# A change to a kernel

A Trainium2 kernel in Tile for eight cores. Each change is traced through the code before it is run; then its result is given, and at the end why.

## The inputs

From the reference program:

~~~python
D_MODEL = 2048
BATCH = 1
SEQ = 256
DEPTH = 2
N_MIXERS = 2
NORM_EPS = 1e-6
SSD_EXPAND = 2
SSD_D_INNER = SSD_EXPAND * D_MODEL
SSD_HEAD_DIM = 64
SSD_N_HEADS = SSD_D_INNER // SSD_HEAD_DIM
SSD_N_GROUPS = 8
SSD_HEADS_PER_GROUP = SSD_N_HEADS // SSD_N_GROUPS
SSD_D_STATE = 128
SSD_CONV_WIDTH = 4
SSD_CHUNK = 128
SSD_CONV_DIM = SSD_D_INNER + 2 * SSD_N_GROUPS * SSD_D_STATE
SSD_IN_DIM = SSD_D_INNER + SSD_CONV_DIM + SSD_N_HEADS
DA_N_HEADS = 16
DA_HEAD_DIM = D_MODEL // DA_N_HEADS // 2
DA_V_DIM = 2 * DA_HEAD_DIM
Q_BLOCK = 128
D_FF = -(-8 * D_MODEL // (3 * 256)) * 256
kernel_name = "hybrid_ssd_diffattn_sandwich"
_drawn_inputs = setup_float32
def setup_float32(seed: int = 0) -> dict:
    key = jax.random.key(0)
    ks = jax.random.split(key, 24)
    n_ssd = (DEPTH + 1) // 2
    n_att = DEPTH // 2
    f32 = jnp.float32
    def nrm(k, shape, scale):
        return jax.random.normal(k, shape, f32) * scale
    def gain(k, shape):
        return 1.0 + 0.02 * jax.random.normal(k, shape, f32)
    dt = jnp.exp(jax.random.uniform(ks[12], (n_ssd, SSD_N_HEADS), f32)
                 * (math.log(0.1) - math.log(0.001)) + math.log(0.001))
    return {
        "x": jax.random.normal(ks[0], (BATCH, SEQ, D_MODEL), f32),
        "norm_mix_pre": gain(ks[1], (DEPTH, D_MODEL)),
        "norm_mix_post": gain(ks[2], (DEPTH, D_MODEL)),
        "norm_ffn_pre": gain(ks[3], (DEPTH, D_MODEL)),
        "norm_ffn_post": gain(ks[4], (DEPTH, D_MODEL)),
        "ffn_w_gate": nrm(ks[5], (DEPTH, D_MODEL, D_FF), D_MODEL ** -0.5),
        "ffn_w_up": nrm(ks[6], (DEPTH, D_MODEL, D_FF), D_MODEL ** -0.5),
        "ffn_w_down": nrm(ks[7], (DEPTH, D_FF, D_MODEL), D_FF ** -0.5),
        "ssd_w_in": nrm(ks[8], (n_ssd, D_MODEL, SSD_IN_DIM), D_MODEL ** -0.5),
        "ssd_conv_w": nrm(ks[9], (n_ssd, SSD_CONV_WIDTH, SSD_CONV_DIM), SSD_CONV_WIDTH ** -0.5),
        "ssd_conv_b": nrm(ks[10], (n_ssd, SSD_CONV_DIM), 0.02),
        "ssd_dt_bias": dt + jnp.log(-jnp.expm1(-dt)),
        "ssd_a_log": jnp.log(jax.random.uniform(ks[11], (n_ssd, SSD_N_HEADS), f32, 1.0, 16.0)),
        "ssd_d": gain(ks[13], (n_ssd, SSD_N_HEADS)),
        "ssd_norm": gain(ks[14], (n_ssd, SSD_D_INNER)),
        "ssd_w_out": nrm(ks[15], (n_ssd, SSD_D_INNER, D_MODEL), SSD_D_INNER ** -0.5),
        "da_w_qkv": nrm(ks[16], (n_att, D_MODEL, 3 * D_MODEL), D_MODEL ** -0.5),
        "da_lambda_q1": nrm(ks[17], (n_att, DA_HEAD_DIM), 0.1),
        "da_lambda_k1": nrm(ks[18], (n_att, DA_HEAD_DIM), 0.1),
        "da_lambda_q2": nrm(ks[19], (n_att, DA_HEAD_DIM), 0.1),
        "da_lambda_k2": nrm(ks[20], (n_att, DA_HEAD_DIM), 0.1),
        "da_subln": gain(ks[21], (n_att, DA_V_DIM)),
        "da_w_out": nrm(ks[22], (n_att, D_MODEL, D_MODEL), D_MODEL ** -0.5),
    }
def setup_float32(seed=0):
    import zlib
    import numpy as np
    out = dict(_drawn_inputs(seed))
    spreads = {}
    factors = {'norm_ffn_post': 3.293,
     'ssd_d': 10.078,
     'da_lambda_k1': 11.421,
     'da_lambda_q2': 4.13,
     'da_lambda_k2': 6.134,
     'da_subln': 40.672}
    for name, (base, spread) in spreads.items():
        noise = np.random.default_rng([zlib.crc32(name.encode()), seed]).standard_normal(out[name].shape)
        drawn = base * np.exp(spread * noise) if base else spread * noise
        out[name] = __import__('jax').numpy.asarray(drawn.astype(out[name].dtype))
    for name, factor in factors.items():
        out[name] = (out[name] * factor).astype(out[name].dtype)
    return out
def setup_inputs():
    return {k: jnp.asarray(v).astype(jnp.bfloat16) for k, v in setup_float32(0).items()}
~~~

## The kernel

This version passes the check below. Parts that the changes do not touch are left out, as marked.

~~~python
import math
import numpy as np
import ml_dtypes
import concourse.tile as tile
import concourse.bass as bass
from concourse import mybir
BF = mybir.dt.bfloat16
F32 = mybir.dt.float32
I32 = mybir.dt.int32
ACTF = mybir.ActivationFunctionType
ALU = mybir.AluOpType
AX = mybir.AxisListType
GROUPS = [list(range(8))]
CORES = ("core_a", "core_b", "hbm")
EPS = 1e-6
KT = 16
FF = 704
def input_shard_spec():
    return {
        "ffn_w_gate": (None, None, CORES),
        "ffn_w_up": (None, None, CORES),
        "ffn_w_down": (None, CORES, None),
        "ssd_w_out": (None, CORES, None),
        "da_w_out": (None, CORES, None),
    }
def _consts():
    i = np.arange(128)
    ident = np.eye(128)
    tri = (i[:, None] <= i[None, :]).astype(np.float32)
    strict = (i[:, None] > i[None, :]).astype(np.float32)
    neg = np.where(i[None, :] <= i[:, None], 0.0, -1e30)
    grp = ((i[:, None] % 32) // 8 == np.arange(32)[None, :] // 8).astype(np.float32) / 2048
    e0 = np.zeros((128, 128))
    e0[0, :] = 1.0
    same = (i[:, None] % 64 // 4 == i[None, :] % 64 // 4).astype(np.float32) / 2048
    return np.concatenate([ident, tri, strict, neg, e0, grp, same], axis=1).astype(ml_dtypes.bfloat16)
def kernel(tc, ins, outs):
    nc = tc.nc
    V, S, P, T, SP = nc.vector, nc.scalar, nc.gpsimd, nc.tensor, nc.sync
# ... lines 40 to 43 left out
    with ExitStack() as st:
        sb = st.enter_context(tc.sbuf_pool(name="sb", bufs=1))
        wk = st.enter_context(tc.sbuf_pool(name="wk", bufs=1))
        wk2 = st.enter_context(tc.sbuf_pool(name="wk2", bufs=2))
        p1_guard = tc.sbuf_pool(name="p1", bufs=1)
        p1 = p1_guard.__enter__()
        ps = st.enter_context(tc.psum_pool(name="ps", bufs=8))
        def psum(dtype=F32, name="p"):
            return ps.tile([128, 512 if dtype == F32 else 1024], dtype, tag="p", name=name)
        ET = mybir.EngineType
        st.enter_context(tc.manual_schedule(engines={ET.PE, ET.Activation, ET.DVE, ET.Pool, ET.SP}))
        weight_dmas = []
        SYNC = mybir.DependencyInfo(mybir.DependencyClass.Sync, mybir.DependencyReason.DATA)
        def wdma(out, in_, depth=None, gate=None):
            i = SP.dma_start(out=out, in_=in_)
            if gate is not None:
                tc.add_manual_dep(i.ins, gate.ins.name, SYNC, reason="pace loads")
            if depth is not None and len(weight_dmas) >= depth:
                tc.add_manual_dep(i.ins, weight_dmas[-depth].ins.name, SYNC, reason="pace loads")
            weight_dmas.append(i)
        x_in = ins["x"]
        xin = [wk.tile([128, 2048], BF, tag=f"partial{h}", name=f"xin{h}") for h in range(2)]
        cst = sb.tile([128, 800], BF, name="cst")
        S.dma_start(out=cst[:], in_=cst_d[:, :])
        ident, tri, strict = cst[:, 0:128], cst[:, 128:256], cst[:, 256:384]
        neg4 = cst[:, 384:512]
        e0 = cst[:, 512:640]
        grp = cst[:, 640:672]
        rowsn = p1.tile([16, 128], BF, name="rowsn")
        S.dma_start(out=rowsn[:], in_=ins["norm_mix_pre"][0].rearrange("(k p) -> k p", p=128))
# ... lines 74 to 76 left out
        win = sb.tile([128, KT, 1288], BF, tag="big1", name="win")
        def load_win(ch, s0, half):
            wdma(win[:, ch * 2:ch * 2 + 2, s0:s0 + 512],
                 w_in[0, ch * 256:ch * 256 + 256, bass.ds(pid * 512 + 4096 * half, 512)].rearrange("(k p) c -> p k c", p=128))
# ... lines 81 to 93 left out
        rows = p1.tile([64, 128], BF, name="rows")
        V.memset(rows[:], 0.0)
        cw, cb = ins["ssd_conv_w"], ins["ssd_conv_b"]
        brow = p1.tile([128, 512], BF, name="brow")
# ... lines 98 to 103 left out
        wout = p1.tile([128, 4, 2048], BF, name="wout")
# ... lines 105 to 108 left out
        def load_wd(i, j0, j1, gate=None):
            if i not in wds:
                wds[i] = sb.tile([128, 6, 2048], BF, tag="wd", name=f"wd{i}")
            for j in range(j0, j1):
                n = 128 if j < 5 else 64
                wdma(wds[i][0:n, j, :], ins["ffn_w_down"][i, j * 128:j * 128 + n, :], 3, gate if j == j0 else None)
            return wds[i]
        gu0a = sb.tile([128, KT, 768], BF, tag="big2a", name="gu0a")
        gu0b = sb.tile([128, KT, 640], BF, tag="big2b", name="gu0b")
        ffw = {0: [(gu0a[:], gu0b[:]), None], 1: [None, None]}
        def load_gu(i, part, c0, c1, gate=None):
            t = ffw[i][0][part]
            for ch in range(c0, c1):
                if part == 0:
                    lst = [("ffn_w_gate", 0, 0, 384, 4), ("ffn_w_up", 384, 0, 384, 4)]
                else:
                    lst = [("ffn_w_gate", 0, 384, 320, 4), ("ffn_w_up", 384, 384, 256, 4)]
                    if ch % 2 == 0:
                        lst.append(("ffn_w_up", 320, 640, 64, 8))
                for nm, d0, s0, n, nk in lst:
                    wdma(t[:, ch * 4:ch * 4 + nk, d0:d0 + n],
                         ins[nm][i, ch * 512:ch * 512 + nk * 128, s0:s0 + n].rearrange("(k p) c -> p k c", p=128), 3, gate)
                    gate = None
        load_gu(0, 0, 0, 3)
        def gu_w(i, j, u, kt):
            if j < 3:
                return ffw[i][0][0][:, kt, u * 384 + j * 128:u * 384 + j * 128 + 128]
            c = 256 if j == 5 else u * 384 + (j - 3) * 128
            return ffw[i][0][1][:, kt, c:c + 128]
        def run(g, n=1):
            for _ in range(n):
                while True:
                    v = next(g, "end")
                    if v == "end":
                        return
                    if v is None:
                        break
        def half(g, n=1):
            for _ in range(n):
                next(g, "end")
        def weave(*gs):
            gs = list(gs)
            while gs:
                for g in list(gs):
                    if next(g, "end") != 0:
                        gs.remove(g)
        same = sb.tile([128, 128], F32, name="same")
        wz = sb.tile([128, 512], BF, name="wz")
        V.memset(wz[:], 0.0)
        mhalf = sb.tile([128, 2], F32, name="mhalf")
        V.memset(mhalf[:], -0.5)
        def warm(n):
            for _ in range(n):
                T.matmul(psum(name="pw")[:], lhsT=wz[:, 0:128], rhs=wz[:], start=True, stop=True)
        def rsqrt_steps(mean, w, tag, add_eps=True):
            if add_eps:
                v = wk2.tile([128, w], F32, tag=f"rq_v{tag}", name="rq_v")
                V.tensor_scalar(v[:], mean, EPS, None, ALU.add)
                mean = v[:]
                yield 0
            y = wk2.tile([128, w], F32, tag=f"rq_y{tag}", name="rq_y")
            P.tensor_tensor(y[:], mean, mhalf[:, 0:w], ALU.pow)
            yield 0
            return y
        def rsqrt(*args):
            g = rsqrt_steps(*args)
            while True:
                try:
                    next(g)
                except StopIteration as e:
                    return e.value
        def reduce_scatter(h, partial, red=None, u=None):
            if red is None:
                red = wk.tile([128, 256], BF, tag=f"red{h}", name="red")
            us = (0, 1) if u is None else (u,)
            dst = [red[v * 64:v * 64 + 64, :] for v in us]
            src = [partial[:, v * 1024:(v + 1) * 1024] for v in us]
            with tc.collective(replica_groups=GROUPS, shared_outs=dst, shared_ins=src, sems=1, stream=f"h{h}") as cc:
                (recv,) = cc.sems
                inc = sum(cc.remote_dma_broadcast_einops(d, p, remote_sem=recv, reduce="R (S t) (c f) -> S (t c) f", op=ALU.add, sizes={"S": 8, "c": 4})
                          for d, p in zip(dst, src))
                cc.wait_inc(recv, inc, acquire=dst, acquire_for_writing=src)
            return red
        stats = [None, None]
        emark = [None]
        def new_stats(h):
            stats[h] = wk2.tile([128, 4], F32, tag=f"st{h}", name="st")
            jk = wk.tile([128, 256], BF, tag="st_j3", name="st_j")
            S.activation(jk[:], xres[h][:], ACTF.Square, accum_out=stats[h][:, 3:4])
        def post_norm(h, red, wpost, last=False):
            st = stats[h]
            mw = wk.tile([128, 256], F32, tag=f"mw{h}", name="mw")
            V.tensor_tensor(mw[:], red[:], wpost[:], ALU.mult)
            jk = wk.tile([128, 256], BF, tag="st_j0", name="st_j")
            marks[h] = S.activation(jk[:], red[:], ACTF.Square, accum_out=st[:, 0:1])
            yield 0
            if not last:
                jk = wk.tile([128, 256], F32, tag="st_j1", name="st_j")
                V.scalar_tensor_tensor(jk[:], mw[:], 2.0, xres[h][:], ALU.mult, ALU.mult, accum_out=st[:, 1:2])
                jk = wk.tile([128, 256], BF, tag="st_j2", name="st_j")
                S.activation(jk[:], mw[:], ACTF.Square, accum_out=st[:, 2:3])
                yield 0
            sums = psum(name="sums")
# ... lines 212 to 217 left out
            else:
                v0 = wk2.tile([128, 1], F32, tag="ex_v0", name="ex_v0")
                V.tensor_scalar(v0[:], sums[:, 0:1], EPS, None, ALU.add)
                r1 = wk2.tile([128, 1], F32, tag="rq_ya", name="rq_y")
                P.tensor_tensor(r1[:], v0[:], mhalf[:, 0:1], ALU.pow)
                ri = wk2.tile([128, 1], F32, tag="ex_ri", name="ex_ri")
                V.reciprocal(ri[:], v0[:])
                s1 = wk2.tile([128, 2], F32, tag="ex_s1", name="ex_s1")
                V.tensor_scalar(s1[:, 1:2], sums[:, 3:4], EPS, None, ALU.add)
                V.tensor_copy(out=s1[:, 0:1], in_=sums[:, 1:2])
                u = wk2.tile([128, 1], F32, tag="ex_u", name="ex_u")
                V.scalar_tensor_tensor(u[:], sums[:, 2:3], ri[:, 0:1], s1[:, 1:2], ALU.mult, ALU.add)
                yield 0
                v = wk2.tile([128, 1], F32, tag="ex_v", name="ex_v")
                V.scalar_tensor_tensor(v[:], s1[:, 0:1], r1[:, 0:1], u[:], ALU.mult, ALU.add)
                r2 = wk2.tile([128, 1], F32, tag="rq_yb", name="rq_y")
                P.tensor_tensor(r2[:], v[:], mhalf[:, 0:1], ALU.pow)
            xn = wk2.tile([128, 256], BF if last else F32, tag=f"xb{h}" if last else f"xn{h}", bufs=1 if last else 2, name="xn")
            V.scalar_tensor_tensor(xn[:], mw[:], r1[:, 0:1], xres[h][:], ALU.mult, ALU.add)
            xres[h] = xn
            return r2
# ... lines 239 to 241 left out
        def exchange(h, red, wpost, wpre, act=False):
            r2 = yield from post_norm(h, red, wpost)
            yield
            hh = wk.tile([128, 256], BF, tag=f"hh{h}", name="hh")
            V.scalar_tensor_tensor(hh[:], xres[h][:], r2[:, 0:1], wpre[:], ALU.mult, ALU.mult)
            yield
            pt = psum(BF, name="pt")
            for f in range(2):
                T.transpose(pt[:, f * 128:(f + 1) * 128], hh[:, f * 128:(f + 1) * 128], ident)
            hl = wk.tile([128, 16, 16], BF, tag=f"hl{h}", name="hl")
            hl_o, hl_i = hl[:].rearrange("p (g c) t -> p g c t", g=4), pt[:, 0:256].rearrange("p (g t c) -> p g c t", g=4, c=4)
            if act:
                hmark[h] = S.activation(hl_o, hl_i, ACTF.Copy)
            else:
                hmark[h] = V.tensor_copy(out=hl_o, in_=hl_i)
            ev = wk.tile([128, 8, 16, 16], BF, tag=f"ev{h}", bufs=1, name="ev")
            ev3 = ev[:].rearrange("p r k t -> p r (k t)")
            with tc.collective(replica_groups=GROUPS, shared_outs=[ev3], sems=1, stream=f"h{h}") as cc:
                (recv,) = cc.sems
                inc = cc.remote_dma_broadcast_einops(ev3, hl[:].rearrange("p k t -> p (k t)"), remote_sem=recv, repeat="R p f -> S p R f")
                cc.wait_inc(recv, inc, acquire=[ev3])
            f = lambda kt: ev[:, :, (kt % 2 * 2 + kt // 8) * 4 + kt // 2 % 4, :]
            hcur[h] = f
            new_stats(h)
        def o3(ap):
            return ap.rearrange("p (r t) -> p r t", r=8)
        def new_partial(h):
            return wk.tile([128, 2048], BF, tag=f"partial{h}", bufs=1, name="partial")
        def outproj_n(partial, n, lhs, wt, scale=None):
            nj = len(lhs)
            po = psum(name="po")
            for j in range(nj):
                T.matmul(po[:], lhsT=lhs[j], rhs=wt[:, j, n * 512:(n + 1) * 512], start=(j == 0), stop=(j == nj - 1))
            emark[0] = S.activation(partial[:, n * 512:(n + 1) * 512], po[:], ACTF.Copy, scale=1.0 if scale is None else scale)
        def outproj(h, lhs, wt, scale=None):
            partial = new_partial(h)
            if h == 1:
                for n in range(4):
                    outproj_n(partial, n, lhs, wt, scale)
                return partial
            po = [psum(name="po") for _ in range(4)]
            for j0 in (0, 2):
                for n in range(4):
                    for j in (j0, j0 + 1):
                        T.matmul(po[n][:], lhsT=lhs[j], rhs=wt[:, j, n * 512:(n + 1) * 512], start=j == 0, stop=j == 3)
            for n in range(4):
                emark[0] = S.activation(partial[:, n * 512:(n + 1) * 512], po[n][:], ACTF.Copy, scale=scale)
            return partial
        hT0 = [None, None]
        vec = sb.tile([128, 64], F32, name="vec")
        vecn = sb.tile([128, 16], F32, name="vecn")
        def init_norm(h):
            hT = wk.tile([128, KT, 128], BF, tag=f"ev{h}", bufs=1, name=f"hT0{h}")
            hT0[h] = hT
            ssq = wk2.tile([128, 2], F32, tag="ssq", name="ssq")
            jk = hT[:, 0:8, :].rearrange("p a b -> p (a b)")
            jk2 = hT[:, 8:16, :].rearrange("p a b -> p (a b)")
            S.activation(jk, xin[h][:, 0:1024], ACTF.Square, scale=2048.0 ** -0.5, accum_out=ssq[:, 0:1])
            V.scalar_tensor_tensor(jk2, xin[h][:, 1024:2048], 1.0 / 2048, xin[h][:, 1024:2048], ALU.mult, ALU.mult, accum_out=ssq[:, 1:2])
            sst = wk2.tile([128, 1], F32, tag="sst", name="sst")
            V.tensor_tensor(sst[:], ssq[:, 0:1], ssq[:, 1:2], ALU.add)
            r0 = rsqrt(sst[:], 1, "i")
            xs = xin[h]
            for q in range(4):
                if q % 2 == 0:
                    V.tensor_scalar(xs[:, q * 512:(q + 1) * 512], xin[h][:, q * 512:(q + 1) * 512], r0[:, 0:1], None, ALU.mult)
                else:
                    S.activation(xs[:, q * 512:(q + 1) * 512], xin[h][:, q * 512:(q + 1) * 512], ACTF.Copy, scale=r0[:, 0:1])
            yield
            for q in range(4):
                pt = psum(BF, name="ptx")
                for k in range(4):
                    T.transpose(pt[:, k * 128:(k + 1) * 128], xs[:, (q * 4 + k) * 128:(q * 4 + k + 1) * 128], ident)
                if h == 0 and q == 0:
                    pr = psum(BF, name="prow")
                    T.transpose(pr[:, 0:16], rowsn[:], ident[0:16, 0:16])
                    V.tensor_copy(out=vecn[:], in_=pr[:, 0:16])
                V.tensor_tensor(hT[:, q * 4:q * 4 + 4, :], pt[:, 0:512].rearrange("p (k t) -> p k t", k=4),
                                vecn[:, q * 4:q * 4 + 4].unsqueeze(2).to_broadcast([128, 4, 128]), ALU.mult)
        U = p1.tile([128, 6, 260], BF, name="U")
        inp = [None, None]
        def in_xbc(h):
# ... lines 324 to 326 left out
            for kt in range(KT):
                s0, s1 = kt == 0, kt == KT - 1
                rhs = hT0[h][:, kt, :]
                for j in range(4):
                    T.matmul(pux[:, j * 128:(j + 1) * 128], lhsT=win[:, kt, j * 128:(j + 1) * 128], rhs=rhs, start=s0 and j == 0, stop=s1, skip_group_check=True)
                for j in range(2):
                    T.matmul(pub[:, j * 128:(j + 1) * 128], lhsT=win[:, kt, 1024 + j * 128:1152 + j * 128], rhs=rhs, start=s0 and j == 0, stop=s1, skip_group_check=True)
                T.matmul(pub[:, 256:264], lhsT=rhs, rhs=win[:, kt, 1280:1288], start=False, stop=s1, skip_group_check=True)
                yield
        def in_z(h):
            pz = psum(name="pz")
            inp[h][2] = pz
            for kt in range(KT):
                T.matmul(pz[:], lhsT=hT0[h][:, kt, :], rhs=win[:, kt, 512:1024], start=kt == 0, stop=kt == KT - 1)
                yield
        warm(22)
        nA, nB = init_norm(0), init_norm(1)
        xA, xB, zA, zB = in_xbc(0), in_xbc(1), in_z(0), in_z(1)
# ... lines 345 to 348 left out
        hp = sb.tile([128, 3, 8], BF, name="hp")
# ... lines 350 to 356 left out
        pr = psum(BF, name="prow")
        T.transpose(pr[:, 0:64], rows[:], ident[0:64, 0:64])
        V.tensor_copy(out=vec[:], in_=pr[:, 0:64])
        vecf = p1.tile([128, 4], F32, name="vecf")
        V.tensor_copy(out=vecf[:], in_=pr[:, 30:34])
        V.tensor_copy(out=same[:], in_=cst[:, 672:800])
        diag = p1.tile([128, 6, 4, 128], BF, name="diag")
        for j in range(6):
            for k in range(4):
                col = k * 4 + j if j < 4 else 16 + (j - 4) * 4 + k
                (V if j < 3 else P).tensor_scalar(diag[:, j, k, :], ident, vec[:, col:col + 1], 1.0, ALU.mult, ALU.mult)
        V.memset(U[:, :, 0:3], 0.0)
        aneg = sb.tile([128, 8], F32, name="aneg")
        S.activation(aneg[:], hp[:, 1, :], ACTF.Exp)
        V.tensor_scalar(aneg[:], aneg[:], -1.0, None, ALU.mult)
        drep = p1.tile([128, 8, 64], BF, name="drep")
        P.tensor_copy(out=drep[:], in_=hp[:, 2, :].unsqueeze(2).to_broadcast([128, 8, 64]))
        lv = sb.tile([128, 4, 64], BF, name="lv")
# ... lines 375 to 377 left out
        for h in range(2):
            t = sb.tile([128, 256], BF, name=f"xres{h}")
# ... lines 380 to 384 left out
        def load_wrep(*norms):
            for nm, i in norms:
                t = sb.tile([128, 256], BF, name=f"wr_{nm}{i}")
                for u in range(2):
                    P.dma_start(out=t[u * 64:u * 64 + 64, :],
                                in_=ins[nm][i:i + 1, u * 1024:(u + 1) * 1024].rearrange("o (c f) -> o c f", c=4).to_broadcast([16, 4, 256]))
                wrep[nm, i] = t
        load_wrep(("norm_mix_post", 0), ("norm_ffn_pre", 0))
        lsum = sb.tile([128, 2], F32, name="lsum")
        ljk = sb.tile([128, 2, 64], F32, name="ljk")
        lex = sb.tile([128, 2], F32, name="lex")
        lam_init = 0.8 - 0.6 * math.exp(-0.3 * 1)
        nlam = sb.tile([128, 1], F32, name="nlam")
        subs = sb.tile([128, 1], F32, name="subs")
        def lam_consts():
            for j in range(2):
                V.scalar_tensor_tensor(ljk[:, j, :], lv[:, 2 * j, :], 1.0, lv[:, 2 * j + 1, :], ALU.mult, ALU.mult, accum_out=lsum[:, j:j + 1])
            yield
            S.activation(lex[:], lsum[:], ACTF.Exp)
            yield
            V.tensor_tensor(nlam[:], lex[:, 1:2], lex[:, 0:1], ALU.subtract)
            V.tensor_scalar(nlam[:], nlam[:], -lam_init, None, ALU.add)
            V.tensor_scalar(subs[:], vec[:, 50:51], 1.0 - lam_init, None, ALU.mult)
        state = p1.tile([128, 512], BF, name="state")
        red = [None, None]
        def ssd(h):
            pux, pub, _ = inp[h]
            off = 3 + 128 * h
            dt = sb.tile([128, 8], F32, name=f"dt{h}")
            V.tensor_tensor(dt[:], pub[:, 256:264], hp[:, 0, :], ALU.add)
            V.tensor_copy(out=U[:, 4:6, off:off + 128], in_=pub[:, 0:256].rearrange("p (j t) -> p j t", j=2))
            dtv = wk2.tile([128, 8], F32, tag="dtv", name="dtv")
            S.activation(dtv[:], dt[:], ACTF.Softplus)
            S.activation(U[:, 0:4, off:off + 128], pux[:].rearrange("p (j t) -> p j t", j=4), ACTF.Copy)
            da = wk2.tile([128, 8], F32, tag="da", name="da")
            V.tensor_tensor(da[:], dtv[:], aneg[:], ALU.mult)
            dah = wk2.tile([128, 8], BF, tag="dah", name="dah")
            V.tensor_copy(out=dah[:], in_=da[:])
            dal = wk2.tile([128, 8], BF, tag="dal", name="dal")
            V.tensor_tensor(dal[:], da[:], dah[:], ALU.subtract)
            dahf = wk2.tile([128, 8], F32, tag="dahf", name="dahf")
            V.tensor_copy(out=dahf[:], in_=dah[:])
            dalf = wk2.tile([128, 8], F32, tag="dalf", name="dalf")
            V.tensor_copy(out=dalf[:], in_=dal[:])
            rh = p1.tile([128, 8, 128], BF, tag="rh", name="rh")
            rl = p1.tile([128, 8, 128], BF, tag="rl", name="rl")
# ... lines 431 to 436 left out
            for j in range(2):
                for k in range(4):
                    T.matmul(pbc[:, j * 128:(j + 1) * 128], lhsT=diag[:, 4 + j, k, :], rhs=U[:, 4 + j, off + k:off + k + 128],
                             start=(k == 0), stop=(k == 3), skip_group_check=True)
            pxc = psum(name="pxc")
            T.matmul(pxc[:], lhsT=e0, rhs=brow[:], start=True, stop=False, skip_group_check=True)
            for j in range(4):
                for k in range(4):
                    T.matmul(pxc[:, j * 128:(j + 1) * 128], lhsT=U[:, j, off + k:off + k + 128], rhs=diag[:, j, k, :],
                             start=False, stop=(k == 3), skip_group_check=True)
            yield
            pg = []
            pcb = psum(name="pcb")
            sm = strict if h == 0 else tri
            T.matmul(pcb[:, 128:136], lhsT=sm, rhs=dah[:], start=True, stop=False, skip_group_check=True)
            T.matmul(pcb[:, 128:136], lhsT=sm, rhs=dal[:], start=False, stop=True, skip_group_check=True)
            for g in range(2):
                p_ = psum(name="pg")
# ... lines 455 to 457 left out
            bc = p1.tile([128, 2, 128], BF, tag="bc", name="bc")
            for j in range(2):
                S.activation(bc[:, j, :], pbc[:, j * 128:(j + 1) * 128], ACTF.Silu, bias=vec[:, 28 + j:29 + j])
            xs = p1.tile([128, 8, 64], BF, tag="xsil", name="xsil")
            emark[0] = S.activation(xs[:].rearrange("p a b -> p (a b)"), pxc[:], ACTF.Silu)
            xdt = p1.tile([128, 8, 64], BF, tag="xdt", name="xdt")
            V.tensor_tensor(xdt[:], xs[:], dtv[:].unsqueeze(2).to_broadcast([128, 8, 64]), ALU.mult)
            dx = p1.tile([128, 8, 64], BF, tag="dx", name="dx")
            V.tensor_tensor(dx[:], xs[:], drep[:], ALU.mult)
            yield 0
            T.matmul(pcb[:, 0:128], lhsT=bc[:, 0, :], rhs=bc[:, 1, :], start=False, stop=True, skip_group_check=True)
            dec = wk2.tile([128, 8], F32, tag="dec", name="dec")
            S.activation(dec[:], pcb[:, 128:136], ACTF.Exp)
            ee = p1.tile([128, 8, 128], BF, tag="ee", name="ee")
# ... lines 472 to 474 left out
            zs = p1.tile([128, 512], BF, tag="zs", name="zs")
# ... lines 476 to 478 left out
            if h == 0:
                T.transpose(pbt[:, 0:128], bc[:, 0, :], ident)
            else:
                pyo = psum(name="pyo")
                T.matmul(pyo[:], lhsT=bc[:, 1, :], rhs=state[:], start=True, stop=True)
            cbm = p1.tile([128, 128], BF, tag="cbm", name="cbm")
# ... lines 485 to 489 left out
            if h == 1:
                yo = p1.tile([128, 8, 64], BF, tag="yo", name="yo")
                V.tensor_tensor(yo[:], pyo[:].rearrange("p (a b) -> p a b", a=8), dec[:].unsqueeze(2).to_broadcast([128, 8, 64]), ALU.mult)
            else:
                bt = p1.tile([128, 128], BF, tag="bt", name="bt")
                V.tensor_copy(out=bt[:], in_=pbt[:, 0:128])
                xw = p1.tile([128, 8, 64], BF, tag="xw", name="xw")
                V.tensor_tensor(xw[:], xdt[:], dec[:].unsqueeze(2).to_broadcast([128, 8, 64]), ALU.mult)
            yield
            py = psum(name="py")
            T.matmul(py[:], lhsT=ident, rhs=dx[:].rearrange("p a b -> p (a b)"), start=True, stop=False, skip_group_check=True)
            for i in range(8):
                T.matmul(py[:, i * 64:(i + 1) * 64], lhsT=mt[:, i, :], rhs=xdt[:, i, :], start=False, stop=True, skip_group_check=True)
            if h == 1:
                T.matmul(py[:], lhsT=ident, rhs=yo[:].rearrange("p a b -> p (a b)"), start=False, stop=True, skip_group_check=True)
            if h == 0:
                pst = psum(name="pst")
                T.matmul(pst[:], lhsT=bt[:], rhs=xw[:].rearrange("p a b -> p (a b)"), start=True, stop=True)
                S.activation(state[:], pst[:], ACTF.Copy)
            yield 0
            if h == 1:
                S.activation(zs[:], inp[h][2][:], ACTF.Silu)
            yield 0
            g = p1.tile([128, 512], BF, tag="g", name="g")
            V.tensor_tensor(g[:], py[:], zs[:], ALU.mult)
            yield 0
            gj = p1.tile([128, 512], BF, tag="gj", name="gj")
            gs = wk2.tile([128, 1], F32, tag="gs", name="gs")
            def gsq():
                S.activation(gj[:], g[:], ACTF.Square, scale=512.0 ** -0.5, accum_out=gs[:])
            if h == 0:
                gsq()
# ... lines 522 to 524 left out
            for j in range(4):
                T.transpose((pgt if j < 2 else pgt2)[:, j * 128:(j + 1) * 128], g[:, j * 128:(j + 1) * 128], ident)
            gT = p1.tile([128, 4, 128], BF, tag="gT", name="gT")
            if h == 0:
                V.tensor_tensor(gT[:], pgt[:, 0:512].rearrange("p (j t) -> p j t", j=4),
                                vec[:, 30:34].unsqueeze(2).to_broadcast([128, 4, 128]), ALU.mult)
            else:
                gT2 = p1.tile([128, 2, 128], BF, tag="gT2", name="gT2")
                for j in range(2, 4):
                    S.activation(gT2[:, j - 2, :], pgt2[:, j * 128:(j + 1) * 128], ACTF.Copy, scale=vec[:, 30 + j:31 + j])
                V.tensor_tensor(gT[:, 0:2, :], pgt[:, 0:256].rearrange("p (j t) -> p j t", j=2),
                                vec[:, 30:32].unsqueeze(2).to_broadcast([128, 2, 128]), ALU.mult)
# ... lines 537 to 541 left out
            gts = [gT[:, j, :] if h == 0 or j < 2 else gT2[:, j - 2, :] for j in range(4)]
            partial = outproj(h, gts, wout, scale=rg[:, 0:1])
            yield
            red[h] = reduce_scatter(h, partial)
        run(xA, 2)
        run(xB, 3)
# ... lines 548 to 573 left out
        dj = sb.tile([128, 1], BF, name="dj")
# ... lines 575 to 585 left out
        half(sB, 2)
        warm(4)
        run(exA)
        run(sB)
        half(sB)
        warm(3)
        run(exA)
        run(exA)
# ... lines 594 to 597 left out
        gu1 = sb.tile([128, KT * 2 * FF], BF, tag="big1", name="gu1")
        ffw[1][0] = (gu1[:, 0:KT * 768].rearrange("p (k c) -> p k c", k=KT), gu1[:, KT * 768:KT * 1408].rearrange("p (k c) -> p k c", k=KT))
        exB = exchange(1, red[1], wrep["norm_mix_post", 0], wrep["norm_ffn_pre", 0])
        p1_guard.__exit__(None, None, None)
        p2 = st.enter_context(tc.sbuf_pool(name="p2", bufs=1, reuse_waits="tile"))
        fmark = [None]
        def ffn(h, i):
            hT = hcur[h]
            act = wk.tile([128, 6, 128], BF, tag="act", name="act")
            for b in range(3):
                pp = psum(name="pp")
                for jj in range(2):
                    j = 2 * b + jj
                    if j < 5:
                        for u in range(2):
                            o = o3(pp[:, (u * 2 + jj) * 128:(u * 2 + jj + 1) * 128])
                            for kt in range(KT):
                                T.matmul(o, lhsT=gu_w(i, j, u, kt), rhs=hT(kt), start=kt == 0, stop=kt == KT - 1, skip_group_check=True)
                            if jj == 0 or u == 0:
                                yield 1
                    else:
                        o = o3(pp[:, 128:256])
                        for kt in range(KT):
                            T.matmul(o, lhsT=gu_w(i, 5, 0, kt), rhs=hT(kt), start=kt == 0, stop=kt == KT - 1, skip_group_check=True)
                sg = wk2.tile([128, 256], BF, tag="sg", name="sg")
                if b < 2:
# ... lines 624 to 630 left out
                yield
            partial = new_partial(h)
            if (h, i) == (0, 0):
                po = [psum(name="po") for _ in range(4)]
                for j in range(6):
                    k = 128 if j < 5 else 64
                    for n in range(4):
                        T.matmul(po[n][:], lhsT=act[0:k, j, :], rhs=ffw[0][1][0:k, j, n * 512:(n + 1) * 512], start=j == 0, stop=j == 5)
                    if j in (1, 2, 3):
                        yield
                for n in range(4):
                    if n % 2 == 0:
                        S.activation(partial[:, n * 512:(n + 1) * 512], po[n][:], ACTF.Copy)
                    else:
                        V.tensor_copy(out=partial[:, n * 512:(n + 1) * 512], in_=po[n][:])
                yield
            else:
                po = [psum(name="po") for _ in range(4)]
                def mm(n, js):
                    for j in js:
                        k = 128 if j < 5 else 64
                        T.matmul(po[n][:], lhsT=act[0:k, j, :], rhs=ffw[i][1][0:k, j, n * 512:(n + 1) * 512],
                                 start=j == (0 if n < 2 else 5), stop=j == (5 if n < 2 else 4))
                def evac(n):
                    S.activation(partial[:, n * 512:(n + 1) * 512], po[n][:], ACTF.Copy)
                mm(0, range(4))
                mm(1, range(4))
# ... lines 658 to 665 left out
                if (h, i) == (1, 1):
                    red[h] = reduce_scatter(h, partial, u=0)
                yield
                for n in (2, 3):
                    mm(n, range(5))
                    evac(n)
                    yield
            if (h, i) == (1, 1):
                reduce_scatter(h, partial, red[h], 1)
            else:
                red[h] = reduce_scatter(h, partial)
        f0A = ffn(0, 0)
        run(f0A)
        ffw[0][1] = load_wd(0, 0, 6, gate=fmark[0])
        half(exB, 2)
        wqkv = p2.tile([128, KT, 768], BF, name="wqkv")
        wda = p2.tile([128, 2, 2048], BF, name="wda")
        def load_qkv(c0, c1, gate=None):
            for ch in range(c0, c1):
                for j in range(3):
                    wdma(wqkv[:, ch * 4:ch * 4 + 4, j * 256:(j + 1) * 256],
                         ins["da_w_qkv"][0, ch * 512:(ch + 1) * 512, bass.ds(pid * 256 + j * 2048, 256)].rearrange("(k p) c -> p k c", p=128), 3, gate)
                    gate = None
        load_qkv(0, 4)
        load_gu(1, 0, 0, 1)
        run(lam)
        half(f0A, 3)
        run(exB)
        run(f0A)
        run(exB)
        run(f0A)
        run(exB)
        run(f0A, 5)
        load_wrep(("norm_ffn_post", 0), ("norm_mix_pre", 1), ("norm_mix_post", 1), ("norm_ffn_pre", 1), ("norm_ffn_post", 1))
        exA = exchange(0, red[0], wrep["norm_ffn_post", 0], wrep["norm_mix_pre", 1])
        f0B = ffn(1, 0)
        run(f0B)
        half(exA, 2)
        run(f0B)
        half(f0B)
        run(exA)
        run(exA)
        run(f0B)
        half(f0B)
        run(exA)
        for j in range(2):
            wdma(wda[:, j, :], ins["da_w_out"][0, j * 128:(j + 1) * 128, :], 3, hmark[0] if j == 0 else None)
        load_gu(1, 0, 1, 4)
        run(f0B, 5)
        QZ = [[p2.tile([128, 2, 128], BF, tag=f"qz{hd}{h}", name="qz") for hd in range(2)] for h in range(2)]
        for h in range(2):
            for hd in range(2):
                V.memset(QZ[h][hd][:], 0.0)
        KTt = [p2.tile([128, 256], BF, tag=f"KTt{hd}", name="KTt") for hd in range(2)]
        Vt = p2.tile([128, 2, 256], BF, name="Vt")
        amark = [None]
        class Attn:
            def __init__(self, h):
                self.h, self.nb, self.nk = h, h + 1, 128 * (h + 1)
            def qk(self):
                h, hT = self.h, hcur[self.h]
                pqk = [psum(name="pqk") for _ in range(2)]
                for hd in range(2):
                    for i, j in enumerate((hd, 2 + hd)):
                        for kt in range(KT):
                            T.matmul(o3(pqk[hd][:, i * 128:(i + 1) * 128]), lhsT=wqkv[:, kt, j * 128:(j + 1) * 128], rhs=hT(kt),
                                     start=kt == 0, stop=kt == KT - 1, skip_group_check=True)
                        if (hd, i) == (1, 0):
                            yield 1
                    amark[0] = V.tensor_copy(out=KTt[hd][:, 128 * h:128 * h + 128], in_=pqk[hd][:, 128:256])
                    for c in range(2):
                        S.activation(QZ[h][hd][64 * c:64 * c + 64, c, :], pqk[hd][64 * c:64 * c + 64, 0:128], ACTF.Copy)
                yield
            def v(self):
                h, hT = self.h, hcur[self.h]
                pv = psum(name="pv")
                for j in range(2):
                    for kt in range(KT):
                        T.matmul(o3(pv[:, j * 128:(j + 1) * 128]), lhsT=wqkv[:, kt, 512 + j * 128:640 + j * 128], rhs=hT(kt),
                                 start=kt == 0, stop=kt == KT - 1, skip_group_check=True)
                    if j == 0:
                        yield 1
                VT = p2.tile([128, 2, 128], BF, tag="VT", name="VT")
                S.activation(VT[:].rearrange("p a t -> p (a t)"), pv[:, 0:256], ACTF.Copy)
                yield
                pvt = psum(BF, name="pvt")
                for hd in range(2):
                    T.transpose(pvt[:, hd * 128:(hd + 1) * 128], VT[:, hd, :], ident)
                S.activation(Vt[:, h, :], pvt[:, 0:256], ACTF.Copy)
                yield
            def softmax(self):
                h, nb, nk = self.h, self.nb, self.nk
                E, sm = [None, None], [None, None]
                self.prb = p2.tile([128, 2, 256], BF, tag="prb", name="prb")
                def norm(hd):
                    rs = wk2.tile([128, 2], F32, tag=f"rs{hd}", name="rs")
                    V.reciprocal(rs[:], sm[hd][:])
                    c1 = wk2.tile([128, 1], F32, tag=f"c1{hd}", name="c1")
                    V.tensor_tensor(c1[:], rs[:, 1:2], nlam[:], ALU.mult)
                    e0s = p2.tile([128, 256], F32, tag="e0s", name="e0s")
                    V.tensor_scalar(e0s[:, 0:nk], E[hd][:, 0, 0:nk], rs[:, 0:1], None, ALU.mult)
                    if h == 1 and hd == 0:
                        yield 1
                    V.scalar_tensor_tensor(self.prb[:, hd, 0:nk], E[hd][:, 1, 0:nk], c1[:, 0:1], e0s[:, 0:nk], ALU.mult, ALU.add)
                    yield 1
                for hd in range(2):
                    mx = wk2.tile([128, 2], F32, tag=f"mx{hd}", name="mx")
                    nmx = wk2.tile([128, 2], F32, tag=f"nmx{hd}", name="nmx")
                    sm[hd] = wk2.tile([128, 2], F32, tag=f"sm{hd}", name="sm")
                    E[hd] = p2.tile([128, 2, 256], BF, tag=f"E{hd}", name="E")
                    pS = psum(name="pS")
                    sv = pS[:].rearrange("p (c s) -> p c s", c=2)
                    for c in range(2):
                        T.matmul(sv[:, c, 0:nk], lhsT=QZ[h][hd][:, c, :], rhs=KTt[hd][:, 0:nk], start=True, stop=False, skip_group_check=True)
                        T.matmul(sv[:, c, nk - 128:nk], lhsT=ident, rhs=neg4[:, 0:128], start=False, stop=True, skip_group_check=True)
                    yield 1
                    V.tensor_reduce(mx[:], sv[:, :, 0:nk], AX.X, ALU.max)
                    V.tensor_scalar(nmx[:], mx[:], -0.125, None, ALU.mult)
                    yield 1
                    for c in range(2):
                        S.activation(E[hd][:, c, 0:nk], sv[:, c, 0:nk], ACTF.Exp, bias=nmx[:, c:c + 1], scale=0.125, accum_out=sm[hd][:, c:c + 1])
                    yield 1
                    if h == 0:
                        yield from norm(hd)
                if h == 1:
                    yield from norm(0)
                    yield from norm(1)
            def out(self):
                h, nb = self.h, self.nb
                pT = psum(BF, name="pT")
                for hd in range(2):
                    for b in range(nb):
                        T.transpose(pT[:, (hd * 2 + b) * 128:(hd * 2 + b + 1) * 128], self.prb[:, hd, b * 128:(b + 1) * 128], ident)
                PT = p2.tile([128, 2, 2, 128], BF, tag="PT", name="PT")
                pTv = pT[:, 0:512].rearrange("p (a b t) -> p a b t", a=2, b=2)
                S.activation(PT[:, :, 0:nb, :], pTv[:, :, 0:nb, :], ACTF.Copy)
                yield 1
                pO = psum(name="pO")
                for hd in range(2):
                    for b in range(nb):
                        T.matmul(pO[:, hd * 128:(hd + 1) * 128], lhsT=PT[:, hd, b, :], rhs=Vt[:, b, hd * 128:(hd + 1) * 128],
                                 start=b == 0, stop=b == nb - 1, skip_group_check=True)
                os_ = wk2.tile([128, 2], F32, tag="os", name="os")
                oj = p2.tile([128, 2, 128], BF, tag="oj", name="oj")
                for hd in range(2):
                    S.activation(oj[:, hd, :], pO[:, hd * 128:(hd + 1) * 128], ACTF.Square, scale=128.0 ** -0.5, accum_out=os_[:, hd:hd + 1])
                ro = rsqrt(os_[:], 2, "o")
                ob = p2.tile([128, 256], BF, tag="ob", name="ob")
                for hd in range(2):
                    S.activation(ob[:, hd * 128:(hd + 1) * 128], pO[:, hd * 128:(hd + 1) * 128], ACTF.Copy, scale=ro[:, hd:hd + 1])
                yield
                poT = psum(BF, name="poT")
                for hd in range(2):
                    T.transpose(poT[:, hd * 128:(hd + 1) * 128], ob[:, hd * 128:(hd + 1) * 128], ident)
                oT = p2.tile([128, 2, 128], BF, tag="oT", name="oT")
                S.activation(oT[:].rearrange("p a t -> p (a t)"), poT[:, 0:256], ACTF.Copy, scale=subs[:, 0:1])
                yield
                partial = new_partial(h)
                for n in range(4):
                    outproj_n(partial, n, [oT[:, j, :] for j in range(2)], wda)
                    if n < 3:
                        yield 1
                red[h] = reduce_scatter(h, partial)
                yield
        aA, aB = Attn(0), Attn(1)
        exB = exchange(1, red[1], wrep["norm_ffn_post", 0], wrep["norm_mix_pre", 1])
        q, sm, v, o = aA.qk(), aA.softmax(), aA.v(), aA.out()
        half(q)
        half(sm, 3)
        run(q)
        half(v)
        half(sm, 4)
        run(v)
        warm(2)
        half(sm)
        half(exB)
        run(v)
        warm(1)
        half(o)
        half(exB)
        load_gu(1, 1, 1, 2, gate=marks[1])
        warm(2)
        half(exB, 2)
        run(o)
        run(exB)
        warm(8)
        run(exB)
        run(o)
        run(exB)
        warm(1)
        run(o)
        exA = exchange(0, red[0], wrep["norm_mix_post", 1], wrep["norm_ffn_pre", 1], act=True)
        q, sm, v, o = aB.qk(), aB.softmax(), aB.v(), aB.out()
        half(q)
        load_gu(1, 1, 0, 1, gate=amark[0])
        load_gu(1, 1, 3, 4)
        half(sm, 2)
        half(exA)
        run(q)
        half(exA)
        half(sm)
        half(v)
        half(sm)
        half(exA)
        run(v)
        half(exA)
        half(sm, 2)
        run(exA)
        half(sm)
        warm(1)
        run(exA)
        half(sm)
        warm(2)
        run(exA)
        half(sm)
        run(v)
        warm(2)
        half(o)
        load_gu(1, 1, 2, 3, gate=hmark[0])
        ffw[1][1] = load_wd(1, 0, 3)
        warm(2)
        run(o)
        f1A = ffn(0, 1)
        half(f1A, 2)
        run(o)
        half(f1A)
        run(o)
        exB = exchange(1, red[1], wrep["norm_mix_post", 1], wrep["norm_ffn_pre", 1])
        run(f1A)
        load_wd(1, 3, 6, gate=fmark[0])
        run(f1A)
        half(exB, 2)
        run(f1A)
        run(exB)
        run(exB)
        run(f1A, 2)
        run(exB)
        run(f1A, 3)
        def final(h):
            yield from post_norm(h, red[h], wrep["norm_ffn_post", 1], last=True)
            xb = xres[h]
            yield
            eo = wk.tile([128, 2048], BF, tag=f"ev{h}", bufs=1, name="eo")
            dst = [eo[:, u * 1024:(u + 1) * 1024] for u in range(2)]
            with tc.collective(replica_groups=GROUPS, shared_outs=dst, sems=1, stream=f"h{h}") as cc:
                (recv,) = cc.sems
                inc = sum(cc.remote_dma_broadcast_einops(dst[u], xb[u * 64:u * 64 + 64, :], remote_sem=recv,
                                                         repeat="R (t c) f -> S (R t) (c f)", sizes={"c": 4}) for u in range(2))
                cc.wait_inc(recv, inc, acquire=dst)
            SP.dma_start(out=out[0, h * 128:(h + 1) * 128, :], in_=eo[:])
        fA = final(0)
        f1B = ffn(1, 1)
        run(f1B)
        half(fA)
        run(f1B)
        run(fA)
        run(fA)
        run(f1B, 6)
        fB = final(1)
        run(fB, 2)
~~~

## The check

Each version is built for the chip and then run in the instruction-level simulator with its race detector on. The run must end, and the outputs must be finite and agree with the reference within bounds. A version can fail by a data race, a semaphore race, a deadlock, NaN or inf, wrong values, a read of memory that it has not written, or a refusal by the build. The simulator fills memory that was never written with NaN and refuses most reads of bytes that still belong to an earlier tile. Tile gives a tile its slot at its first write; tiles of one tag take their slots in the order in which the code first writes them, while other ready work may be reordered; a deadlock over slots is found when the kernel is built.

## Change 1, to the kernel above

~~~diff
--- before.py
+++ after.py
@@ -800,31 +800,34 @@
                 pTv = pT[:, 0:512].rearrange("p (a b t) -> p a b t", a=2, b=2)
                 S.activation(PT[:, :, 0:nb, :], pTv[:, :, 0:nb, :], ACTF.Copy)
                 yield 1
+                pOT = psum(name="pOT")
+                for hd in range(2):
+                    for b in range(nb):
+                        T.matmul(pOT[:, hd * 128:(hd + 1) * 128], lhsT=Vt[:, b, hd * 128:(hd + 1) * 128], rhs=PT[:, hd, b, :],
+                                 start=b == 0, stop=b == nb - 1, skip_group_check=True)
                 pO = psum(name="pO")
                 for hd in range(2):
                     for b in range(nb):
                         T.matmul(pO[:, hd * 128:(hd + 1) * 128], lhsT=PT[:, hd, b, :], rhs=Vt[:, b, hd * 128:(hd + 1) * 128],
                                  start=b == 0, stop=b == nb - 1, skip_group_check=True)
+                oT = p2.tile([128, 2, 128], BF, tag="oT", name="oT")
+                S.activation(oT[:].rearrange("p a t -> p (a t)"), pOT[:, 0:256], ACTF.Copy, scale=subs[:, 0:1])
                 os_ = wk2.tile([128, 2], F32, tag="os", name="os")
                 oj = p2.tile([128, 2, 128], BF, tag="oj", name="oj")
                 for hd in range(2):
-                    S.activation(oj[:, hd, :], pO[:, hd * 128:(hd + 1) * 128], ACTF.Square, scale=128.0 ** -0.5, accum_out=os_[:, hd:hd + 1])
+                    V.scalar_tensor_tensor(oj[:, hd, :], pO[:, hd * 128:(hd + 1) * 128], 1.0 / 128, pO[:, hd * 128:(hd + 1) * 128],
+                                           ALU.mult, ALU.mult, accum_out=os_[:, hd:hd + 1])
                 ro = rsqrt(os_[:], 2, "o")
-                ob = p2.tile([128, 256], BF, tag="ob", name="ob")
-                for hd in range(2):
-                    S.activation(ob[:, hd * 128:(hd + 1) * 128], pO[:, hd * 128:(hd + 1) * 128], ACTF.Copy, scale=ro[:, hd:hd + 1])
-                yield
-                poT = psum(BF, name="poT")
-                for hd in range(2):
-                    T.transpose(poT[:, hd * 128:(hd + 1) * 128], ob[:, hd * 128:(hd + 1) * 128], ident)
-                oT = p2.tile([128, 2, 128], BF, tag="oT", name="oT")
-                S.activation(oT[:].rearrange("p a t -> p (a t)"), poT[:, 0:256], ACTF.Copy, scale=subs[:, 0:1])
                 yield
                 partial = new_partial(h)
                 for n in range(4):
-                    outproj_n(partial, n, [oT[:, j, :] for j in range(2)], wda)
-                    if n < 3:
-                        yield 1
+                    po = [psum(name="po") for _ in range(2)]
+                    for j in range(2):
+                        T.matmul(po[j][:], lhsT=oT[:, j, :], rhs=wda[:, j, n * 512:(n + 1) * 512], start=True, stop=True)
+                    tmp = wk2.tile([128, 512], F32, tag="otmp", name="otmp")
+                    S.activation(tmp[:], po[0][:], ACTF.Copy, scale=ro[:, 0:1])
+                    V.scalar_tensor_tensor(partial[:, n * 512:(n + 1) * 512], po[1][:], ro[:, 1:2], tmp[:], ALU.mult, ALU.add)
+                    yield 1
                 red[h] = reduce_scatter(h, partial)
                 yield
         aA, aB = Attn(0), Attn(1)
@@ -845,14 +848,14 @@
         half(exB)
         load_gu(1, 1, 1, 2, gate=marks[1])
         warm(2)
-        half(exB, 2)
+        half(exB)
         run(o)
+        half(exB)
         run(exB)
-        warm(8)
+        half(o, 2)
         run(exB)
-        run(o)
+        half(o, 2)
         run(exB)
-        warm(1)
         run(o)
         exA = exchange(0, red[0], wrep["norm_mix_post", 1], wrep["norm_ffn_pre", 1], act=True)
         q, sm, v, o = aB.qk(), aB.softmax(), aB.v(), aB.out()
@@ -886,8 +889,6 @@
         warm(2)
         run(o)
         f1A = ffn(0, 1)
-        half(f1A, 2)
-        run(o)
         half(f1A)
         run(o)
         exB = exchange(1, red[1], wrep["norm_mix_post", 1], wrep["norm_ffn_pre", 1])
~~~

### Trace

1. Hunks in order.
 - `Attn.out`, top: new PSUM tile `pOT` (tag "p") takes Vtᵀ·PT. `oT` (p2, tag "oT") is now evacuated from `pOT`, before the norm is known.
 - `Attn.out`, statistics: the two ScalarE `Square` activations become `V.scalar_tensor_tensor` with `pO[...]` as both tensor inputs.
 - `Attn.out`: `ob`, `poT` and two transposes go, along with one bare yield.
 - `Attn.out`, projection: per n, two `po` tiles, new `tmp` (wk2, tag "otmp", 512 fp32), one ScalarE scale and one VectorE combine. A `yield 1` now also follows n = 3.
 - Driver, batch A: `half(exB, 2)` is split, `warm(8)` and `warm(1)` go, and `half(o, 2)` appears twice.
 - Driver, batch B: `half(f1A, 2)` and `run(o)` go.

2. Is the `pOT` product the transpose of `pO`? `lhsT=Vt[:, b, hd*128:...]` is [s, v] and `rhs=PT[:, hd, b, :]` is [s, t], so the output is [v, t]. `pO` is [t, v]. For h=0, nb=1: one matmul per hd with start and stop both true. For h=1, nb=2: b=0 starts, b=1 accumulates, and hd=0 is complete before hd=1 starts. The Trainium skill states that a start clears bits over the whole bank but not data. Columns 0:128 are already final when hd=1 clears the bits. `Vt[:, 0, :]` was written by batch A's `v` and `Vt[:, 1, :]` by batch B's; both `run(v)` calls precede the run of `o` that reads them. The product is right.

3. Does the algebra survive? The old path was oT = subs[v]·transpose(ro[t,hd]·pO). The new one keeps subs on partitions v in `oT` and applies ro on rows t after the projection: partial = ro0·(oT0ᵀ·wda0) + ro1·(oT1ᵀ·wda1). `po[j]` uses `lhsT=oT[:, j, :]`, so rows are t and `ro[:, 0:1]`, `ro[:, 1:2]` are per-row scalars. It matches. The statistic scale 1/128 equals (128^-0.5)². Bank use: `po[j]` is 512 fp32, one bank each.

4. Are the operands of the new VectorE statistic legal? The line is `V.scalar_tensor_tensor(oj[:, hd, :], pO[:, hd * 128:(hd + 1) * 128], 1.0 / 128, pO[:, hd * 128:(hd + 1) * 128], ALU.mult, ALU.mult, accum_out=...)`. Both in0 and in1 are tensor operands, and both lie in the PSUM bank of `pO`. The Trainium skill's PSUM page states that a VectorE instruction may take at most one tensor input from PSUM, and that the chip reads a second as zeros without reporting an error. Pointer scalars are exempt, but the second `pO` is a [128,128] tensor and not a pointer scalar. The removed form was a ScalarE Square with one PSUM input. The comparable self-square in `init_norm` reads `xin[h]` in SBUF twice, and the accumulating product in `post_norm` uses `mw` and `xres`, both SBUF. In `ssd`, `py` pairs with SBUF `zs`, `pyo` with SBUF `dec`. In the printed code no other VectorE instruction has two PSUM tensors. This breaks an operand rule on both passes of the hd loop, in both batches, on every schedule.

5. What follows if the instruction is not refused? With in1 read as zero, each product is 0 and `os_` is 0. `rsqrt` adds EPS 1e-6, so `ro` is 1000 for every row and head. The per-head norm is lost: heads and rows keep their raw size. The later post norm removes a scale common to a row but not the imbalance between the 16 heads. That gives finite wrong values, so the fault would surface there instead.

6. The other new VectorE instruction: `V.scalar_tensor_tensor(partial[...], po[1][:], ro[:, 1:2], tmp[:], ...)` has one PSUM tensor, one SBUF tensor and a pointer scalar. Legal. `tmp` is written in full by `S.activation(tmp[:], po[0][:], ...)` just before. The output is bf16 in SBUF.

7. Do the generators still land in the right places? Batch A: `half(o)` reaches the PT yield and `run(o)` the bare yield after `rsqrt`. The first `half(o, 2)` does n=0,1 and the second n=2,3. The final `run(o)` executes `reduce_scatter` and sets `red[0]` before `exchange(0, red[0], ...)`. exB keeps four halves and three runs, and is complete before batch B's `qk` reads `hcur[1]`. Batch B: `half(o)`, `run(o)` to the bare yield, `half(f1A)`, then `run(o)` passes four `yield 1` values and stops after `reduce_scatter`; `red[1]` is set before exB is built. f1A had three halves inside block b=0 and now has one; the following `run(f1A)` reaches the same yield at the end of b=0, as far as the printed lines show. The left-out lines of `ffn` hold the rest. Stream order between h0 and h1 collectives is unchanged.

8. Can PSUM slots run out? At the widest, `pp` of f1A or exB's `sums` is held while `po` takes two tiles per n, each read at once, with `pOT` and `pO` possibly not yet released. That is about five of eight. The removed `warm` calls only took and released slots, with no wait attached. No cycle is seen.

9. Who else touches `partial{h}`? The writer is now VectorE rather than ScalarE; the previous reader is a `reduce_scatter` with `acquire_for_writing=src`, and Tile orders the new writer through the reuse of the slot of tag `partial{h}`. `emark[0]` is no longer updated here; no printed later line reads it.

10. Space. "otmp" adds 2·2048 = 4096 B in wk2, which stays open while p1 is open. Printed tiles, in bytes: big1 45056, wd 24576, big2a 24576, big2b 20480, sum 114688; wk about 25600; wk2 about 8400; small sb about 9600; p1 about 48200 with `mt` assumed at 2048. This makes about 206500, then about 210600 with the growth, against about 208 KiB. The margin is about 2.2 KB, and the left-out lines may allocate more, so the exact total cannot be formed. Step 7's phase p2 (about 44000) is smaller than p1. This stays a second, uncertain risk of the same kind.

11. Weighing. The schedule, slots and algebra hold in the printed code. The certain fault is the pair of PSUM tensor inputs in step 4, present in the instruction itself and therefore met at the build if operands are checked there. Wrong values are the fallback if no check exists, and the tight SBUF total also points to a refusal. The forecast is a refusal by the build over the doubly PSUM-sourced VectorE instruction.

Verdict before the run: the build refuses it (chance of passing: 14 in 100).

### Result

The version was refused by the build.

~~~text
AssertionError: scalar_tensor_tensor: in0 and in1 cannot both be in PSUM; an instruction reads at most one non-scalar input from PSUM (copy one to SBUF first)
~~~

## Trying a fix

Step 4 found it: the message's in0 and in1 are the two `pO` slices of the `oj` statistic. A repair must put one in SBUF; `oj` can hold that copy. Step 10's growth is cured too: `tmp` moves to `p2`. No other printed instruction repeats the slip.

~~~diff
--- before.py
+++ after.py
@@ -816,5 +816,6 @@
                 oj = p2.tile([128, 2, 128], BF, tag="oj", name="oj")
                 for hd in range(2):
-                    V.scalar_tensor_tensor(oj[:, hd, :], pO[:, hd * 128:(hd + 1) * 128], 1.0 / 128, pO[:, hd * 128:(hd + 1) * 128],
+                    V.tensor_copy(out=oj[:, hd, :], in_=pO[:, hd * 128:(hd + 1) * 128])
+                    V.scalar_tensor_tensor(oj[:, hd, :], pO[:, hd * 128:(hd + 1) * 128], 1.0 / 128, oj[:, hd, :],
                                            ALU.mult, ALU.mult, accum_out=os_[:, hd:hd + 1])
                 ro = rsqrt(os_[:], 2, "o")
@@ -825,5 +826,5 @@
                     for j in range(2):
                         T.matmul(po[j][:], lhsT=oT[:, j, :], rhs=wda[:, j, n * 512:(n + 1) * 512], start=True, stop=True)
-                    tmp = wk2.tile([128, 512], F32, tag="otmp", name="otmp")
+                    tmp = p2.tile([128, 512], F32, tag="otmp", bufs=2, name="otmp")
                     S.activation(tmp[:], po[0][:], ACTF.Copy, scale=ro[:, 0:1])
                     V.scalar_tensor_tensor(partial[:, n * 512:(n + 1) * 512], po[1][:], ro[:, 1:2], tmp[:], ALU.mult, ALU.add)
~~~

The statistic now reads one PSUM tensor and one SBUF tensor. Rounding one factor to bf16 disturbs a mean of 128 squares only slightly. With two `otmp` slots the printed `p2` tiles total 43520 + 4096 = 47616 bytes, close to the roughly 48200 counted for `p1` with `mt` assumed at 2048. Left-out lines and a slot or order fault that the refusal hid remain the main risks. Chance of passing: 80 in 100.

The patched version passed the check.

The run confirms the two edits together for the check; the patched version was not run on a chip. The patch cures the fault for the check: the statistic stays on VectorE, at the cost of one extra copy per head. "A repair must put one in SBUF" holds only while VectorE keeps the product; the old ScalarE `Square` would also meet the rule. Moving `tmp` takes away the growth of `wk2` that step 10 counted, but no run showed a space fault, so the move is a precaution. It was not tested alone, and its space total partly rests on the assumed `mt`.

## Why change 1 failed

The rule is the Trainium skill's, from its PSUM page: a VectorE instruction takes at most one tensor input from PSUM, pointer scalars not counted. The build refuses the instruction for its own operands, so neither schedule nor data matters. Before the change, ScalarE's `ACTF.Square` protected these lines, because it squares a single operand.

On a chip. The build refuses this version, so no program exists and nothing reaches a chip.

The trace in hindsight. The forecast was right, and step 4 decided it. One claim of step 11 does not hold: "the tight SBUF total also points to a refusal". By step 10's own numbers, about 210600 against about 208 KiB, the printed total fits, and the refusal was over operands. In step 8, "with no wait attached" is too strong: a matmul of `warm` writes a slot of tag "p" and may have to wait for the last use of the tile that held the slot before. The pass does not settle that total for `wk2`, because the patched version takes `tmp` from `p2`. Within the check it bears out the rescaling algebra of steps 2 and 3 and the driver order of step 7. It also shows that the PSUM slots of step 8 do not deadlock, though the count of five there stays an estimate. Step 5's fallback was never reached.

To carry over. When a VectorE instruction takes two tensor inputs, with or without an accumulator, check which memory each lies in: at most one may lie in PSUM, and pointer scalars do not count. A self-product of a PSUM tile uses two PSUM tensor inputs, where the ScalarE `Square` form needs only one.
